# A change to a kernel

A Trainium2 kernel in raw Bass. Each change is traced through the code before it is run; then its result is given, and at the end why.

## The inputs

From the reference program:

~~~python
D_MODEL = 2048
BATCH = 1
SEQ = 256
DEPTH = 1
HEAD_DIM = 128
D_MIX = D_MODEL
N_MIX_HEADS = D_MIX // HEAD_DIM
RET_HEADS = N_MIX_HEADS // 4
GDN_HEADS = (N_MIX_HEADS - RET_HEADS) // 2
MOBA_HEADS = N_MIX_HEADS - RET_HEADS - GDN_HEADS
RET_W = RET_HEADS * HEAD_DIM
GDN_W = GDN_HEADS * HEAD_DIM
MOBA_W = MOBA_HEADS * HEAD_DIM
IN_WIDTH = 4 * RET_W + 4 * GDN_W + 2 * GDN_HEADS + 4 * MOBA_W
RET_CHUNK = 128
GDN_CHUNK = 64
GDN_CONV = 4
MOBA_BLOCK = 256
MOBA_TOP_K = 3
MOBA_Q_BLOCK = 64
RMS_EPS = 1e-6
kernel_name = 'hymba_style_retention_gdn_moba_block'
_drawn_inputs = setup_inputs
def setup_inputs(seed: int = 0) -> dict:
    key = jax.random.key(seed)
    ks = jax.random.split(key, 12)
    f32 = jnp.float32
    x = jax.random.normal(ks[0], (BATCH, SEQ, D_MODEL), f32)
    norm_w = 1.0 + 0.02 * jax.random.normal(ks[1], (DEPTH, D_MODEL), f32)
    w_in = jax.random.normal(ks[2], (DEPTH, D_MODEL, IN_WIDTH), f32) * D_MODEL ** -0.5
    conv_w = jax.random.normal(ks[3], (DEPTH, GDN_CONV, 3 * GDN_W), f32) * GDN_CONV ** -0.5
    a_log = jnp.log(jax.random.uniform(ks[4], (DEPTH, GDN_HEADS), f32, minval=1.0, maxval=16.0))
    dt = jnp.exp(jax.random.uniform(ks[5], (DEPTH, GDN_HEADS), f32,
                                    minval=math.log(1e-3), maxval=math.log(0.1)))
    dt_bias = dt + jnp.log(-jnp.expm1(-dt))
    ret_norm_w = 1.0 + 0.02 * jax.random.normal(ks[6], (DEPTH, RET_HEADS, HEAD_DIM), f32)
    gdn_norm_w = 1.0 + 0.02 * jax.random.normal(ks[7], (DEPTH, HEAD_DIM), f32)
    q_norm_w = 1.0 + 0.02 * jax.random.normal(ks[8], (DEPTH, HEAD_DIM), f32)
    k_norm_w = 1.0 + 0.02 * jax.random.normal(ks[9], (DEPTH, HEAD_DIM), f32)
    w_out = jax.random.normal(ks[10], (DEPTH, D_MIX, D_MODEL), f32) * D_MIX ** -0.5
    return {'x': x, 'norm_w': norm_w, 'w_in': w_in, 'conv_w': conv_w, 'a_log': a_log,
            'dt_bias': dt_bias, 'ret_norm_w': ret_norm_w, 'gdn_norm_w': gdn_norm_w,
            'q_norm_w': q_norm_w, 'k_norm_w': k_norm_w, 'w_out': w_out}
def setup_inputs(seed=0):
    import zlib
    import numpy as np
    out = dict(_drawn_inputs(seed))
    spreads = {}
    factors = {'norm_w': 3.392, 'ret_norm_w': 8.0, 'gdn_norm_w': 8.0, 'q_norm_w': 8.0, 'k_norm_w': 8.0}
    for name, (base, spread) in spreads.items():
        noise = np.random.default_rng([zlib.crc32(name.encode()), seed]).standard_normal(out[name].shape)
        drawn = base * np.exp(spread * noise) if base else spread * noise
        out[name] = jnp.asarray(drawn.astype(out[name].dtype))
    for name, factor in factors.items():
        out[name] = (out[name] * factor).astype(out[name].dtype)
    return out
~~~

## The kernel

This version passes the check below. Parts that the changes do not touch are left out, as marked.

~~~python
from contextlib import ExitStack
import numpy as np
import concourse.bass as bass
from concourse import mybir
F32 = mybir.dt.float32
F32R = mybir.dt.float32r
ALU = mybir.AluOpType
ACT = mybir.ActivationFunctionType
AX = mybir.AxisListType
P = 128
D = 2048
T = 256
C = T // P
KC = D // P
RET, GDN, MOBA = 4, 6, 6
# ... lines 16 to 20 left out
EPS = 1e-6
SCALE = float(P) ** -0.5
CONV = 4
PAD = CONV - 1
TK = 2
TPH = KC // TK
UPT = 4 * TK
HEADS = RET + GDN + MOBA
GROUPS = HEADS + D // 512
NRAW, NSPLIT, LEAD = 8, 4, 3
# ... lines 31 to 37 stand in the diff
K_FIRST = K_POW + 8
K_LEVEL = K_FIRST
K_DECAY = K_LEVEL + LEVELS * P
K_DIST = K_DECAY + RET * P
K_KDEC = K_DIST + 3 * P
K_QDEC = K_KDEC + RET
K_COLS = K_QDEC + RET
R_CONV = 0
R_NORM = R_CONV + CONV * 3 * GDN
R_RET = R_NORM + KC
R_GDN = R_RET + RET
# ... lines 49 to 62 stand in the diff
    t[:, K_ID:K_ID + P] = p == c
    t[:, K_UP:K_UP + P] = p <= c
    t[:, K_ONE:K_ONE + P] = 1
# ... lines 66 to 78 left out
def layer(nc, x, norm_w, w_in, conv_w, a_log, dt_bias, ret_norm_w, gdn_norm_w, q_norm_w, k_norm_w, w_out,
          table, out):
    ctx = ExitStack()
    with ctx:
        def sb(name, shape, dt=F32):
            return ctx.enter_context(nc.sbuf_tensor(name, shape, dt))
        sems = {}
        def S(name):
            if name not in sems:
                sems[name] = ctx.enter_context(nc.semaphore(name))
            return sems[name]
# ... lines 90 to 92 left out
        hT = sb("hT", [P, KC, 2, T], F32R)
        yT = sb("yT", [P, KC, 2, T], F32R)
        cst = sb("cst", [P, K_COLS])
        prow = sb("prow", [R_ROWS, P])
        pcol = sb("pcol", [P, R_ROWS])
        raw = sb("raw", [P, 2, 4, PAD + T])
        ev_lo = sb("ev_lo", [P, 4, T])
        cv = sb("cv", [P, 2 * 3 * T])
        th = sb("th", [P, 2 * 3 * T])
        kq = sb("kq", [P, 2, C, 2, P])
        sq = sb("sq", [P, 2, C, 2, P])
# ... lines 104 to 106 left out
        ee = sb("ee", [P, 4, P])
        er = sb("er", [P, 4, P])
# ... lines 109 to 115 left out
        v0 = sb("v0", [P, 2, P])
        v0s = sb("v0s", [P, 2, P])
        v1 = sb("v1", [P, 2, P])
        st = sb("st", [P, 2, P])
        os_ = sb("os", [P, 2, C, P])
        on = sb("on", [P, 2, C, P])
        yf = sb("yf", [P, 2, T])
# ... lines 123 to 127 left out
        sm = sb("sm", [P, 128])
        pj = [ctx.enter_context(nc.psum_tensor(f"pj{s}", [P, 512], F32)) for s in range(4)]
        mx = [ctx.enter_context(nc.psum_tensor(f"mx{s}", [P, 512], F32)) for s in range(4)]
        ident = cst[:, K_ID:K_ID + P]
# ... lines 132 to 138 stand in the diff
        def chunk_in(h, s, c):
            return raw[:, h, s, PAD + c * P:PAD + (c + 1) * P]
        def lo_count(n, vec):
            v = n // TPH * len(VEC_LO) + sum(q < n % TPH for q in VEC_LO)
            return v if vec else n - v
        def wait_lo(eng, n):
            if n % TPH in VEC_LO:
                eng.wait_ge(S("lo_vec"), lo_count(n + 1, True))
# ... lines 147 to 159 left out
        def low_part(eng, n, name):
            eng.wait_ge(S("hi_done"), n + 1)
            eng.tensor_tensor(w_lo[:, n % NSPLIT, :], w_raw[:, n % NRAW, :],
                              w_hi[:, n % NSPLIT, :].bitcast(F32), ALU.subtract).then_inc(S(name), 1)
# ... lines 164 to 172 stand in the diff
                rows = slice(q * TK * P, (q + 1) * TK * P)
# ... lines 174 to 180 stand in the diff
                    heads = {"gdn": GDN, "ret": RET, "moba": MOBA}[kind]
                    col = {"gdn": GDN_COL, "ret": RET_COL, "moba": MOBA_COL}[kind]
                    h = 2 * j + group % 2
# ... lines 184 to 186 left out
                    for k in range(TK):
                        sp.dma_start(dst[:, k], src[:, k]).then_inc(S(f"w_in{n % NRAW}"), 16)
# ... lines 189 to 199 left out
            for n in range(TILES):
# ... lines 201 to 205 left out
                if n == NRAW // 2 - 1:
                    sp.dma_start(cst[:, K_FIRST:], table[:, K_FIRST:]).then_inc(S("cst_in2"), 16)
            load_x(6)
# ... lines 209 to 214 stand in the diff
            act.dma_start(prow[R_Q:R_K, :], q_norm_w).then_inc(S("param_in3"), 16)
            act.dma_start(prow[R_K:R_ROWS, :], k_norm_w).then_inc(S("param_in4"), 16)
            act.dma_start(wab[:, :, :], w_in[0, :, AB_COL:AB_COL + AB].rearrange("(k p) c -> p k c", p=P)).then_inc(S("wab_in"), 16)
            act.dma_start(bias[:, 0, :], a_log[0:1, :].broadcast_to([P, GDN])).then_inc(S("bias_in"), 16)
            act.dma_start(bias[:, 1, :], dt_bias[0:1, :].broadcast_to([P, GDN])).then_inc(S("bias_in1"), 16)
            def high_part(n):
                act.wait_ge(S(f"w_in{n % NRAW}"), 16 * TK * (n // NRAW + 1))
                if n >= NSPLIT:
                    wait_used(act, n - NSPLIT)
                act.activation(w_hi[:, n % NSPLIT, :], w_raw[:, n % NRAW, :], ACT.Copy).then_inc(S("hi_done"), 1)
# ... lines 225 to 233 left out
            def advance(u):
                for v in range(pos[0], min(u, 64 * GROUPS)):
                    if evacuated(v):
                        evacuate_low(*evacuated(v))
                    if v % UPT == 0 and v // UPT + LEAD < TILES:
                        high_part(v // UPT + LEAD)
                    if v > 64 * HEADS and v % 64 == 0:
                        send(2 * (v // 64 - HEADS) - 2)
# ... lines 242 to 264 stand in the diff
            act.wait_ge(S("negabs_z"), 1)
# ... lines 266 to 271 stand in the diff
            def gate_tanh(p):
                act.wait_ge(S("evac"), 8 * (p + 1))
                if p:
                    act.wait_ge(S("yf_done"), p)
                act.activation(zg[:, :, :], raw[:, :, 3, PAD:], ACT.Tanh, scale=0.5).then_inc(S("tanh_z"), 1)
# ... lines 277 to 290 stand in the diff
                act.wait_ge(S("conv_v"), 2 * j + 2)
                act.activation(th3[:, :, 2], cv3[:, :, 2], ACT.Tanh, scale=0.5).then_inc(S("tanh_v"), 1)
                advance(U["gram"])
                act.wait_ge(S("g_norm"), j + 1)
                act.activation(ktok[:, :, :], mx[3][:, 0:2 * P].rearrange("p (h c) -> p h c", h=2), ACT.Copy).then_inc(S("ktok"), 1)
                advance(U["vtok"])
                act.wait_ge(S("vtok"), j + 1)
                act.wait_ge(S("g_scalars"), j + 1)
                for n in range(4):
                    act.activation(vr[:, n, :], mx[2][:, n * P:(n + 1) * P], ACT.Copy,
                                   scale=sm[:, 40 + n:41 + n]).then_inc(S("vr"), 1)
# ... lines 302 to 307 left out
                act.activation(v0[:, :, :], mx[3][:, 0:2 * P].rearrange("p (h c) -> p h c", h=2), ACT.Copy).then_inc(S("v0"), 1)
                advance(U["s1"])
                act.wait_ge(S("s1_psum"), j + 1)
                act.activation(st[:, :, :], mx[1][:, 0:2 * P].rearrange("p (h c) -> p h c", h=2), ACT.Copy).then_inc(S("st"), 1)
                advance(U["v1"])
                act.wait_ge(S("v1_psum"), j + 1)
                act.activation(v1[:, :, :], mx[1][:, 2 * P:4 * P].rearrange("p (h c) -> p h c", h=2), ACT.Copy).then_inc(S("v1"), 1)
                advance(U["o"])
# ... lines 316 to 323 stand in the diff
                    act.wait_ge(S("os_sq"), 4 * p + n) if 4 * p + n else None
                    act.activation(xs[:, 0, :], os_[:, n // 2, n % 2, :], ACT.Square,
                                   accum_out=sm[:, 48 + n:49 + n]).then_inc(S("os_sq"), 1)
# ... lines 327 to 332 stand in the diff
                act.activation(vr[:, :, :], four(mx[1][:, :]), ACT.Copy).then_inc(S("r_vr"), 1)
                for h in range(2):
                    act.activation(ktok[:, h, :], mx[2][:, h * P:(h + 1) * P], ACT.Copy,
                                   scale=cst[:, K_KDEC + 2 * j + h:K_KDEC + 2 * j + h + 1]).then_inc(S("r_ktok"), 1)
                advance(U["s1"])
                act.wait_ge(S("r_s1_psum"), j + 1)
                act.activation(st[:, :, :], mx[3][:, 0:2 * P].rearrange("p (h c) -> p h c", h=2), ACT.Copy).then_inc(S("r_st"), 1)
                advance(U["o"])
                act.wait_ge(S("o_psum"), p + 1)
                act.activation(os_[:, :, :, :], mx[2][:, :].rearrange("p (h c e) -> p h c e", h=2, c=C), ACT.Copy).then_inc(S("os"), 1)
                squares(p)
                advance(U["tr"])
                split_y(p, Y_BLOCK["ret"] + 2 * j)
            def mix_moba(p, j, base):
                U = {k: base + v for k, v in U_MOBA.items()}
# ... lines 348 to 353 stand in the diff
                act.activation(vr[:, :, :], four(mx[1][:, :]), ACT.Copy).then_inc(S("m_vr"), 1)
                advance(U["score"])
                act.wait_ge(S("score"), j + 1)
                for h in range(2):
                    for c in range(C):
                        a, b = (0, P) if c == 0 else (P, 3 * P)
                        act.activation(lg[:, h, a:b], mx[(0, 3)[h]][:, a:b], ACT.Copy,
                                       scale=sm[:, 64 + 4 * h + c:65 + 4 * h + c]).then_inc(S("m_lg"), 1)
                for n in range(4):
# ... lines 363 to 365 left out
                    act.activation(pr[:, h, a:b], lg[:, h, a:b], ACT.Exp, bias=sm[:, 72 + n:73 + n],
                                   accum_out=sm[:, 76 + n:77 + n]).then_inc(S("m_exp"), 1)
# ... lines 368 to 382 left out
        def _(pool):
            pos = [0]
            def advance(u):
                for v in range(pos[0], min(u, 64 * GROUPS)):
                    n = v // UPT + LEAD
                    if v % UPT == 0 and n < TILES and n % TPH not in VEC_LO:
                        low_part(pool, n, "lo_pool")
                pos[0] = max(pos[0], u)
            def power(dst, src, n):
                return pool.tensor_tensor(sm[:, dst:dst + n], sm[:, src:src + n], cst[:, K_POW:K_POW + n], ALU.pow)
            pool.memset(raw[:, :, :, 0:PAD], 0.0).then_inc(S("pad_zero"), 1)
            pool.wait_ge(S("cst_in"), 16)
            pool.wait_ge(S("ms_done"), 1)
            power(6, 4, 2).then_inc(S("rstd_done"), 1)
# ... lines 397 to 461 stand in the diff
            for p, (kind, j) in enumerate(PAIRS):
                {"gdn": mix_gdn, "ret": mix_ret, "moba": mix_moba}[kind](p, j, 128 * (p + 1))
# ... lines 464 to 466 left out
        def _(dve):
# ... lines 468 to 472 left out
                dve.tensor_tensor(raw[:, g % 2, s, PAD:], pj[s][:, 0:T], ev_lo[:, s, :], ALU.add).then_inc(S("evac"), 1)
            def residual(n):
# ... lines 475 to 479 left out
                dve.tensor_tensor(sq[:, n % 2].rearrange("p c k t -> p (c k t)"), pj[n % 4][:, :],
                                  cv[:, (n % 3) * 512:(n % 3 + 1) * 512], ALU.add).then_inc(S("out_ready"), 1)
            def advance(u):
                for v in range(pos[0], min(u, 64 * GROUPS)):
                    if evacuated(v):
                        evacuate(*evacuated(v))
                    n = v // UPT + LEAD
                    if v % UPT == 0 and n < TILES and n % TPH in VEC_LO:
                        low_part(dve, n, "lo_vec")
                    if v > 64 * HEADS and v % 64 == 0:
# ... lines 490 to 513 stand in the diff
                ins.then_inc(S("ab_step"), 1)
                dve.wait_ge(S("ab_step"), steps[0])
            def over_chunks(ap):
                return ap.unsqueeze(1).broadcast_to([P, C, GDN])
# ... lines 518 to 531 left out
            link(dve.tensor_tensor(ab[:, A_T2], ab[:, A_T2], ab[:, A_L], ALU.add))
            link(dve.scalar_tensor_tensor(ab[:, A_T2], ab[:, A_Z], 0.0, ab[:, A_T2], ALU.max, ALU.add))
            dve.wait_ge(S("expa_done"), 1)
            link(dve.tensor_tensor(ab[:, A_T2], ab[:, A_T2], over_chunks(sm[:, 16:16 + GDN]), ALU.mult))
# ... lines 536 to 541 stand in the diff
            dve.tensor_tensor(ab[:, A_T2, 0, :], mx[1][:, C * GDN:(C + 1) * GDN], ab[:, A_GC, 0, :], ALU.subtract).then_inc(S("gc_done"), 1)
            dve.wait_ge(S("egc_done"), 2)
            link(dve.tensor_scalar(ab[:, A_NEGC], ab[:, A_EGC], -1.0, None, ALU.mult))
            dve.tensor_tensor(sm[:, 22:23], pcol[:, R_Q:R_Q + 1], pcol[:, R_K:R_K + 1], ALU.mult).then_inc(S("wqk0"), 1)
            dve.wait_ge(S("wqk0"), 1)
            dve.tensor_scalar(sm[:, 23:24], sm[:, 22:23], SCALE, None, ALU.mult).then_inc(S("wqk"), 1)
            dve.tensor_scalar(sm[:, 96:96 + RET + 1], pcol[:, R_RET:R_GDN + 1], 0.5, None, ALU.mult).then_inc(S("halfw"), 1)
# ... lines 549 to 551 left out
            def rms_factor(p, gdn):
                dve.wait_ge(S("os_sq"), 4 * p + 4)
                if gdn:
                    dve.tensor_tensor(sm[:, 104:108], sm[:, 48:52], sm[:, 112:116], ALU.mult).then_inc(S("o_ms0"), 1)
                    dve.wait_ge(S("o_ms0"), p + 1)
                    dve.tensor_scalar(sm[:, 52:56], sm[:, 104:108], EPS, None, ALU.add).then_inc(S("o_ms"), 1)
                    dve.wait_ge(S("o_pow"), p + 1)
                    dve.tensor_tensor(sm[:, 60:64], sm[:, 56:60], sm[:, 108:112], ALU.mult).then_inc(S("o_fac"), 1)
                else:
# ... lines 561 to 566 stand in the diff
                def tap(h, s, k):
                    return pcol[:, R_CONV + k * 3 * GDN + s * GDN + 2 * j + h:][:, 0:1]
                def conv(h, s, name):
                    at = {0: 1, 1: 0, 2: 2}[s]
                    dst = cv3[:, h, at]
                    dve.wait_ge(S("evac"), 8 * p + 4 * h + s + 1)
                    ins = dve.tensor_scalar(dst, raw[:, h, s, 0:T], tap(h, s, 0), None, ALU.mult)
                    for k in range(1, CONV):
                        conv_step[0] += 1
                        ins.then_inc(S("conv_step"), 1)
                        dve.wait_ge(S("conv_step"), conv_step[0])
# ... lines 578 to 583 stand in the diff
                    dve.tensor_scalar(dd[:, n, :], mx[2][:, n * P:(n + 1) * P], ab[:, A_NGC, c, 2 * j + h:2 * j + h + 1], 0.0,
                                      ALU.add, ALU.min).then_inc(S("clip_done"), 1)
# ... lines 586 to 589 left out
                for h in range(2):
                    dve.wait_ge(S("tanh_kq"), 2 * j + h + 1)
                    dve.wait_ge(S("conv_kq"), 2 * j + h + 1)
                    for i in range(2):
                        dve.scalar_tensor_tensor(kq[:, h, :, i, :], th3[:, h, i].rearrange("p (c t) -> p c t", c=C), 1.0,
                                                 cv3[:, h, i].rearrange("p (c t) -> p c t", c=C), ALU.add, ALU.mult).then_inc(S("silu_kq"), 1)
# ... lines 596 to 601 stand in the diff
                advance(U["gram"])
                dve.wait_ge(S("gram"), j + 1)
                dve.tensor_scalar(sm[:, 24:32], mx[3][:, 2 * P:2 * P + 8], 4 * EPS, None, ALU.add).then_inc(S("g_norm"), 1)
                dve.wait_ge(S("g_pow"), j + 1)
# ... lines 606 to 611 stand in the diff
                dve.scalar_tensor_tensor(sm[:, 112:116], sm[:, 108:112], 1.0 / P, sm[:, 108:112], ALU.mult, ALU.mult).then_inc(S("g_q2"), 1)
                for h in range(2):
                    dve.tensor_tensor(sm[:, 44 + 2 * h:46 + 2 * h], rk[:, 2 * h:2 * h + 2], ab[:, A_BETA, :, 2 * j + h], ALU.mult).then_inc(S("g_b"), 1)
                    dve.tensor_tensor(sm[:, 116 + h:117 + h], rk[:, 2 * h:2 * h + 1], ab[:, A_ELAST, 0, 2 * j + h:2 * j + h + 1], ALU.mult).then_inc(S("g_el"), 1)
                dve.wait_ge(S("g_b"), 2 * j + 2)
                dve.tensor_tensor(gt[:, :, :], ident.unsqueeze(1).broadcast_to([P, 4, P]),
                                  sm[:, 44:48].unsqueeze(2).broadcast_to([P, 4, P]), ALU.mult).then_inc(S("gt"), 1)
                dve.wait_ge(S("er2"), j + 1)
# ... lines 620 to 640 left out
                for h in range(2):
                    dve.scalar_tensor_tensor(vr[:, 2 * h + 1, :], mx[0][:, h * P:(h + 1) * P], ab[:, A_NEGC, 1, 2 * j + h:2 * j + h + 1],
                                             vr[:, 2 * h + 1, :], ALU.mult, ALU.add).then_inc(S("vr1"), 1)
                advance(U["o"])
                dve.wait_ge(S("os"), p + 1)
                for h in range(2):
                    ins = dve.scalar_tensor_tensor(os_[:, h, 1, :], mx[0][:, (2 + h) * P:(3 + h) * P], ab[:, A_EGC, 1, 2 * j + h:2 * j + h + 1],
# ... lines 648 to 655 stand in the diff
                for h in range(2):
                    ins = dve.scalar_tensor_tensor(yf[:, h, :], psum[:, h * T:(h + 1) * T], weights[h], zg[:, h, :], ALU.mult, ALU.mult)
                    if h == 1:
                        ins.then_inc(S("yf_done"), 1)
# ... lines 660 to 665 stand in the diff
                for h in range(2):
                    dec = cst[:, K_DECAY + (2 * j + h) * P:K_DECAY + (2 * j + h + 1) * P].unsqueeze(1).broadcast_to([P, C, P])
                    dve.tensor_tensor(aT[:, 2 * h:2 * h + 2, :], mx[0][:, h * T:(h + 1) * T].rearrange("p (c t) -> p c t", c=C), dec,
                                      ALU.mult).then_inc(S("r_at"), 1)
                advance(U["o"])
                dve.wait_ge(S("os"), p + 1)
# ... lines 672 to 677 left out
                advance(U["tr"])
                gated_pair(p, mx[0], [sm[:, 96 + 2 * j + h:97 + 2 * j + h] for h in range(2)])
# ... lines 680 to 685 stand in the diff
                dve.wait_ge(S("m_nrm"), j + 1)
                dve.tensor_scalar(sm[:, 80:88], mx[3][:, 0:8], 1.0 / P, EPS, ALU.mult, ALU.add).then_inc(S("m_norm"), 1)
                advance(U["bc"])
                dve.wait_ge(S("m_bc"), j + 1)
                for h in range(2):
                    dve.scalar_tensor_tensor(vT[:, h, :], raw[:, h, 1, PAD:], sm[:, 23:24], mx[2][:, h * T:(h + 1) * T], ALU.mult, ALU.mult).then_inc(S("knT"), 1)
                advance(U["score"])
                for h in range(2):
# ... lines 694 to 696 left out
                    dve.scalar_tensor_tensor(lg[:, h, :], cst[:, K_DIST:K_DIST + 3 * P], slope, lg[:, h, :], ALU.mult, ALU.add).then_inc(S("m_alibi"), 1)
                    dve.wait_ge(S("m_alibi"), 2 * j + h + 1)
                    for c in range(C):
# ... lines 700 to 707 stand in the diff
                advance(U["o"])
                dve.wait_ge(S("otr"), p + 1)
# ... lines 710 to 721 left out
        def _(pe):
            pos = [0]
            def unit(v):
# ... lines 725 to 729 left out
                lo = w_lo[:, n % NSPLIT, :].rearrange("p (k c) -> p k c", k=TK)
                if g < HEADS:
# ... lines 732 to 737 stand in the diff
                    def low(**kw):
                        return pe.matmul(pj[s][:, 0:T], lo[:, k, cols], hT[:, kc, 0, :], **kw)
# ... lines 740 to 748 left out
                else:
                    k, c, half = r // 4, r // 2 % 2, r % 2
                    kc = (t % TPH) * TK + k
                    first, last = kc == 0, kc == KC - 1
# ... lines 753 to 775 left out
            def stream(u):
                for v in range(pos[0], min(u, 64 * GROUPS)):
                    unit(v)
                pos[0] = max(pos[0], u)
            pe.wait_ge(S("cst_in"), 16)
# ... lines 781 to 797 stand in the diff
                for k in range(KC):
                    for i, (a, w) in enumerate(((0, wab_hi), (1, wab_hi), (0, wab_lo))):
# ... lines 800 to 806 stand in the diff
            pe.matmul(mx[1][:, C * GDN:(C + 1) * GDN], ones, ab[:, A_G, 0, :], start=True, stop=True).then_inc(S("cum_psum"), 1)
            def mix_gdn(p, j, base):
# ... lines 809 to 819 stand in the diff
                pe.wait_ge(S("silu_kq"), 4 * j + 4)
                for h in range(2):
                    for c in range(C):
# ... lines 823 to 825 left out
                pe.wait_ge(S("sq"), 2 * j + 2)
                for h in range(2):
                    for c in range(C):
                        for i in range(2):
                            at = 2 * P + 4 * h + 2 * c + i
# ... lines 831 to 885 left out
                pe.wait_ge(S("v0"), j + 1)
                pe.wait_ge(S("v1"), j + 1)
                for h in range(2):
# ... lines 889 to 896 stand in the diff
                    ins = pe.transpose(bank[:, n * P:(n + 1) * P], on[:, n // 2, n % 2, :], ident)
# ... lines 898 to 903 stand in the diff
                for h in range(2):
                    for c in range(C):
# ... lines 906 to 930 left out
            def mix_moba(p, j, base):
                U = {k: base + v for k, v in U_MOBA.items()}
                pr = th[:, 6 * P:12 * P].rearrange("p (h c) -> p h c", h=2)
                pt = [kq[:, h].rearrange("p c k t -> p (c k t)") for h in range(2)]
# ... lines 935 to 947 left out
                for n in range(4):
                    at = 64 + 4 * (n // 2) + 2 + n % 2
# ... lines 950 to 996 left out
~~~

## The check

Each version is built for the chip and then run in the instruction-level simulator with its race detector on. The run must end, and the outputs must be finite and agree with the reference within bounds. A version can fail by a data race, a semaphore race, a deadlock, NaN or inf, wrong values, a read of memory that it has not written, or a refusal by the build. The simulator fills memory that was never written with NaN and refuses most reads of bytes that still belong to an earlier tile.

## Change 1, to the kernel above

~~~diff
--- before.py
+++ after.py
@@ -31,7 +31,7 @@
 TILES = GROUPS * TPH
 PAIRS = [("gdn", 0), ("gdn", 1), ("gdn", 2), ("ret", 0), ("ret", 1), ("moba", 0), ("moba", 1), ("moba", 2)]
 Y_BLOCK = {"ret": 0, "gdn": RET, "moba": RET + GDN}
-VEC_LO = (3, 7)
+VEC_LO = (1, 3, 5, 7)
 LEVELS = 7
 K_ID, K_UP, K_ONE = 0, P, 2 * P
 K_POW = 3 * P
@@ -49,14 +49,15 @@
 R_Q = R_GDN + 1
 R_K = R_Q + 1
 R_ROWS = R_K + 1
-U_GDN = {"gram": 30, "vtok": 34}
+U_GDN = {"gram": 30, "vtok": 33}
 for _l in range(LEVELS):
-    U_GDN[f"x{_l}"] = 38 + 10 * _l
-    U_GDN[f"y{_l}"] = 41 + 10 * _l
-    U_GDN[f"t{_l}"] = 44 + 10 * _l
-U_GDN.update(v0=105, s1=108, ks=111, v1=115, o=119, tr=124)
-U_RET = {"gram": 6, "s1": 12, "qs": 18, "o": 18, "tr": 36}
-U_MOBA = {"nrm": 6, "bc": 14, "score": 22, "pt": 40, "o": 48}
+    U_GDN[f"x{_l}"] = 40 + 10 * _l
+    U_GDN[f"y{_l}"] = 43 + 10 * _l
+    U_GDN[f"t{_l}"] = 47 + 10 * _l
+U_GDN.update(v0=107, s1=111, ks=115, v1=119, o=123)
+U_TAIL = 4
+U_RET = {"gram": 8, "s1": 14, "qs": 20, "o": 20, "tr": 38}
+U_MOBA = {"nrm": 8, "bc": 16, "score": 22, "pt": 40, "o": 48}
 def constants():
     t = np.zeros((P, K_COLS), np.float64)
     p, c = np.arange(P)[:, None], np.arange(P)[None, :]
@@ -132,7 +133,12 @@
         upper = cst[:, K_UP:K_UP + P]
         ones = cst[:, K_ONE:K_ONE + P]
         x_sb = w_raw[:, NRAW // 2:, :].rearrange("p a n -> p (a n)").rearrange("p (c n) -> p c n", c=C)
-        xn = cv[:, :], th[:, :]
+        junk_a, junk_v = kq[:, :].rearrange("p h c k t -> p (h c k t)"), sq[:, :].rearrange("p h c k t -> p (h c k t)")
+        rstd_row = yf[:, 0, :]
+        def h_tmp(k, n=1):
+            buf = (cv, th)[k // 2 % 6 // 3]
+            at = k // 2 % 3 * 512 + k % 2 * T
+            return buf[:, at:at + n * T]
         def four(ap):
             return ap.rearrange("p (n c) -> p n c", c=P)
         A_G, A_BETA, A_GC, A_NGC, A_EGC, A_NEGC, A_GL, A_Z, A_E, A_U, A_L, A_T1, A_T2, A_T3, A_ELAST, A_TB = range(16)
@@ -164,9 +170,8 @@
         block = ctx.enter_context(nc.Block())
         @block.sync
         def _(sp):
+            sp.dma_start(cst[:, 0:K_FIRST], table[:, 0:K_FIRST]).then_inc(S("cst_in"), 16)
             sp.dma_start(x_sb[:, 0, :], x[0, 0:P, :]).then_inc(S("x0_in"), 16)
-            sp.dma_start(prow[R_NORM:R_RET, :], norm_w[0].rearrange("(k p) -> k p", p=P)).then_inc(S("norm_in"), 16)
-            sp.dma_start(cst[:, 0:K_FIRST], table[:, 0:K_FIRST]).then_inc(S("cst_in"), 16)
             sp.dma_start(x_sb[:, 1, :], x[0, P:T, :]).then_inc(S("x1_in"), 16)
             def load(n):
                 group, q = n // TPH, n % TPH
@@ -174,7 +179,7 @@
                 if n >= NRAW:
                     wait_lo(sp, n - NRAW)
                 elif n >= NRAW // 2:
-                    sp.wait_ge(S("hT_psum"), KC)
+                    sp.wait_ge(S("hT_psum"), 8)
                 dst = w_raw[:, n % NRAW, :].rearrange("p (k n) -> p k n", k=TK)
                 if group < HEADS:
                     kind, j = PAIRS[group // 2]
@@ -209,6 +214,7 @@
             load_x(7)
         @block.scalar
         def _(act):
+            act.dma_start(prow[R_NORM:R_RET, :], norm_w[0].rearrange("(k p) -> k p", p=P)).then_inc(S("norm_in"), 16)
             act.dma_start(prow[R_CONV:R_NORM, :], conv_w[0].rearrange("j (t c) -> (j t) c", c=P)).then_inc(S("param_in"), 16)
             act.dma_start(prow[R_RET:R_GDN, :], ret_norm_w[0]).then_inc(S("param_in1"), 16)
             act.dma_start(prow[R_GDN:R_Q, :], gdn_norm_w).then_inc(S("param_in2"), 16)
@@ -242,23 +248,26 @@
                         send(2 * (v // 64 - HEADS) - 1)
                 pos[0] = max(pos[0], u)
             act.wait_ge(S("x0_in"), 16)
-            act.activation(xn[0][:, 0:1024], x_sb[:, 0, 0:1024], ACT.Square, accum_out=sm[:, 0:1]).then_inc(S("ss_done"), 1)
-            act.activation(xn[1][:, 0:1024], x_sb[:, 0, 1024:], ACT.Square, accum_out=sm[:, 1:2]).then_inc(S("ss_done"), 1)
+            act.activation(junk_a,
+                           x_sb[:, 0, 0:1024], ACT.Square, accum_out=sm[:, 0:1]).then_inc(S("ss_act"), 1)
             act.wait_ge(S("x1_in"), 16)
-            act.wait_ge(S("ss_done"), 2)
-            act.activation(xn[0][:, 0:1024], x_sb[:, 1, 0:1024], ACT.Square, accum_out=sm[:, 2:3]).then_inc(S("ss_done"), 1)
-            act.activation(xn[1][:, 0:1024], x_sb[:, 1, 1024:], ACT.Square, accum_out=sm[:, 3:4]).then_inc(S("ss_done"), 1)
-            for n in range(LEAD):
-                high_part(n)
+            act.wait_ge(S("ss_act"), 1)
+            act.activation(junk_a, x_sb[:, 1, 0:1024], ACT.Square, accum_out=sm[:, 2:3]).then_inc(S("ss_act"), 1)
+            high_part(0)
+            for k in range(KC):
+                act.wait_ge(S("h_tmp"), k // 2 + 1)
+                act.activation(hT[:, k, 0, :], h_tmp(k), ACT.Copy,
+                               scale=pcol[:, R_NORM + k:R_NORM + k + 1]).then_inc(S("h_hi"), 1)
+                if k == 1 or k == 3:
+                    high_part(k // 2 + 1)
+                if k % 2 and k >= 5:
+                    advance(UPT * (k // 2 - 1))
             act.wait_ge(S("wab_in"), 16)
             act.activation(wab_hi[:, :, :], wab[:, :, :], ACT.Copy).then_inc(S("wab_hi_done"), 1)
-            act.wait_ge(S("pcol_done"), 1)
-            for k in range(KC):
-                act.wait_ge(S("hT_psum"), k + 1)
-                act.activation(hT[:, k, 0, :], (pj + mx)[k % 8][:, 0:T], ACT.Copy,
-                               scale=pcol[:, R_NORM + k:R_NORM + k + 1]).then_inc(S("h_hi"), 1)
+            advance(64)
             act.wait_ge(S("bias_in"), 16)
             act.activation(sm[:, 16:16 + GDN], bias[:, 0, :], ACT.Exp).then_inc(S("expa_done"), 1)
+            advance(65)
             act.wait_ge(S("ab_psum"), 1)
             act.activation(ab[:, A_TB], mx[0][:, 0:2 * AB].rearrange("p (c h) -> p c h", c=C)[:, :, GDN:], ACT.Tanh,
                            scale=0.5).then_inc(S("tanh_b"), 1)
@@ -266,6 +275,7 @@
             act.activation(ab[:, A_E], ab[:, A_T1], ACT.Exp).then_inc(S("exp_z"), 1)
             act.wait_ge(S("one_plus"), 1)
             act.activation(ab[:, A_L], ab[:, A_U], ACT.Ln).then_inc(S("ln_u"), 1)
+            advance(90)
             act.wait_ge(S("gc_done"), 1)
             act.activation(ab[:, A_EGC], ab[:, A_GC], ACT.Exp).then_inc(S("egc_done"), 1)
             act.activation(ab[:, A_ELAST, 0, :], ab[:, A_T2, 0, :], ACT.Exp).then_inc(S("egc_done"), 1)
@@ -277,14 +287,21 @@
             def split_y(p, y0):
                 act.wait_ge(S("yf_done"), p + 1)
                 act.activation(yT[:, y0:y0 + 2, 0, :], yf[:, :, :], ACT.Copy).then_inc(S("y_hi"), 1)
+            def tail(p):
+                if p and PAIRS[p - 1][0] == "gdn":
+                    split_y(p - 1, Y_BLOCK["gdn"] + 2 * PAIRS[p - 1][1])
             def mix_gdn(p, j, base):
                 U = {k: base + v for k, v in U_GDN.items()}
-                advance(base + 12)
+                advance(base + 1)
+                tail(p)
                 th3, cv3 = (b[:, :].rearrange("p (h s t) -> p h s t", h=2, s=3) for b in (th, cv))
                 for h in range(2):
-                    advance(base + 12 + 6 * h)
+                    advance(base + 10 + 8 * h)
                     act.wait_ge(S("conv_kq"), 2 * j + h + 1)
                     act.activation(th3[:, h, 0:2], cv3[:, h, 0:2], ACT.Tanh, scale=0.5).then_inc(S("tanh_kq"), 1)
+                for h in range(2):
+                    act.wait_ge(S("silu_kq"), 4 * j + 2 * h + 2)
+                    act.activation(sq[:, h], kq[:, h], ACT.Square).then_inc(S("sq"), 1)
                 gate_tanh(p)
                 act.wait_ge(S("clip_done"), 4 * (j + 1))
                 act.activation(ee[:, :, :], dd[:, :, :], ACT.Exp).then_inc(S("exp_decay"), 1)
@@ -316,8 +333,6 @@
                 act.wait_ge(S("o_psum"), p + 1)
                 act.activation(os_[:, :, :, :], mx[2][:, :].rearrange("p (h c e) -> p h c e", h=2, c=C), ACT.Copy).then_inc(S("os"), 1)
                 squares(p)
-                advance(U["tr"])
-                split_y(p, Y_BLOCK["gdn"] + 2 * j)
             def squares(p):
                 act.wait_ge(S("os_full"), p + 1)
                 for n in range(4):
@@ -327,6 +342,7 @@
             def mix_ret(p, j, base):
                 U = {k: base + v for k, v in U_RET.items()}
                 advance(base + 1)
+                tail(p)
                 gate_tanh(p)
                 advance(U["gram"])
                 act.wait_ge(S("r_vtok"), j + 1)
@@ -348,6 +364,10 @@
                 lg = th[:, 0:6 * P].rearrange("p (h c) -> p h c", h=2)
                 pr = th[:, 6 * P:12 * P].rearrange("p (h c) -> p h c", h=2)
                 advance(base + 1)
+                for h in range(2):
+                    act.wait_ge(S("evac"), 8 * p + 4 * h + 2)
+                    act.activation(sq[:, h].rearrange("p c k t -> p (c k t)").rearrange("p (s t) -> p s t", s=2),
+                                   raw[:, h, 0:2, PAD:], ACT.Square).then_inc(S("m_sq"), 1)
                 gate_tanh(p)
                 advance(U["nrm"])
                 act.wait_ge(S("m_vtok"), j + 1)
@@ -397,65 +417,43 @@
             for n in range(LEAD):
                 if n not in VEC_LO:
                     low_part(pool, n, "lo_pool")
+            advance(56)
             pool.wait_ge(S("wab_hi_done"), 1)
             pool.tensor_tensor(wab_lo[:, :, :], wab[:, :, :], wab_hi[:, :, :].bitcast(F32), ALU.subtract).then_inc(S("wab_lo_done"), 1)
             def split_y(p, y0):
                 pool.wait_ge(S("y_hi"), p + 1)
                 pool.tensor_tensor(yT[:, y0:y0 + 2, 1, :], yf[:, :, :], yT[:, y0:y0 + 2, 0, :].bitcast(F32),
                                    ALU.subtract).then_inc(S("y_lo"), 1)
+            def tail(p):
+                if p and PAIRS[p - 1][0] == "gdn":
+                    split_y(p - 1, Y_BLOCK["gdn"] + 2 * PAIRS[p - 1][1])
             def rms_power(p):
                 pool.wait_ge(S("o_ms"), p + 1)
                 power(56, 52, 4).then_inc(S("o_pow"), 1)
             def mix_gdn(p, j, base):
                 U = {k: base + v for k, v in U_GDN.items()}
-                advance(base + 12)
-                for h in range(2):
-                    pool.wait_ge(S("silu_kq"), 4 * j + 2 * h + 2)
-                    pool.tensor_tensor(sq[:, h], kq[:, h], kq[:, h], ALU.mult).then_inc(S("sq"), 1)
+                advance(base + 1)
+                tail(p)
                 advance(U["gram"])
                 pool.wait_ge(S("g_norm"), j + 1)
                 power(32, 24, 8).then_inc(S("g_pow"), 1)
-                pool.wait_ge(S("exp_decay"), j + 1)
-                pool.tensor_tensor(er[:, :, :], ee[:, :, :], upper.unsqueeze(1).broadcast_to([P, 4, P]), ALU.mult).then_inc(S("er1"), 1)
-                pool.wait_ge(S("er1"), j + 1)
-                pool.wait_ge(S("g_pow"), j + 1)
-                pool.tensor_tensor(ee[:, :, :], er[:, :, :],
-                                   sm[:, 32:40].rearrange("p (n k) -> p n k", k=2)[:, :, 0:1].broadcast_to([P, 4, P]),
-                                   ALU.mult).then_inc(S("er2"), 1)
                 for l in range(LEVELS):
                     advance(U[f"x{l}"])
                 advance(U["o"])
                 rms_power(p)
-                pool.wait_ge(S("o_fac"), p + 1)
-                pool.tensor_tensor(on[:, :, :, :].rearrange("p h c e -> p (h c) e"), os_[:, :, :, :].rearrange("p h c e -> p (h c) e"),
-                                   sm[:, 60:64].unsqueeze(2).broadcast_to([P, 4, P]), ALU.mult).then_inc(S("on"), 1)
-                advance(U["tr"])
-                split_y(p, Y_BLOCK["gdn"] + 2 * j)
             def mix_ret(p, j, base):
                 U = {k: base + v for k, v in U_RET.items()}
+                advance(base + 1)
+                tail(p)
                 advance(U["o"])
                 rms_power(p)
-                pool.wait_ge(S("o_fac"), p + 1)
-                pool.tensor_tensor(on[:, :, :, :].rearrange("p h c e -> p (h c) e"), os_[:, :, :, :].rearrange("p h c e -> p (h c) e"),
-                                   sm[:, 60:64].unsqueeze(2).broadcast_to([P, 4, P]), ALU.mult).then_inc(S("on"), 1)
                 advance(U["tr"])
                 split_y(p, Y_BLOCK["ret"] + 2 * j)
             def mix_moba(p, j, base):
                 U = {k: base + v for k, v in U_MOBA.items()}
-                for h in range(2):
-                    pool.wait_ge(S("evac"), 8 * p + 4 * h + 2)
-                    pool.tensor_tensor(sq[:, h].rearrange("p c k t -> p (c k t)").rearrange("p (s t) -> p s t", s=2),
-                                       raw[:, h, 0:2, PAD:], raw[:, h, 0:2, PAD:], ALU.mult).then_inc(S("m_sq"), 1)
                 advance(U["nrm"])
                 pool.wait_ge(S("m_norm"), j + 1)
                 power(64, 80, 8).then_inc(S("m_pow"), 1)
-                advance(U["score"])
-                for n in range(4):
-                    h, c = n // 2, n % 2
-                    a, b = (0, P) if c == 0 else (P, 3 * P)
-                    pr = th[:, 6 * P:12 * P].rearrange("p (h c) -> p h c", h=2)
-                    pool.wait_ge(S("m_rec"), j + 1)
-                    pool.tensor_scalar(pr[:, h, a:b], pr[:, h, a:b], sm[:, 88 + n:89 + n], None, ALU.mult).then_inc(S("m_prob"), 1)
                 advance(U["o"])
                 split_y(p, Y_BLOCK["moba"] + 2 * j)
             advance(128)
@@ -490,24 +488,46 @@
                         residual(2 * (v // 64 - HEADS) - 2)
                         residual(2 * (v // 64 - HEADS) - 1)
                 pos[0] = max(pos[0], u)
+            for c in range(C):
+                dve.wait_ge(S(f"x{c}_in"), 16)
+                if c:
+                    dve.wait_ge(S("ss_vec"), c)
+                dve.scalar_tensor_tensor(junk_v, x_sb[:, c, 1024:], 1.0, x_sb[:, c, 1024:], ALU.mult, ALU.mult,
+                                         accum_out=sm[:, 2 * c + 1:2 * c + 2]).then_inc(S("ss_vec"), 1)
+            dve.wait_ge(S("params_psum"), 1)
+            dve.tensor_copy(pcol[:, :], mx[3][:, 0:R_ROWS]).then_inc(S("pcol_done"), 1)
+            dve.wait_ge(S("ss_vec"), C)
+            dve.wait_ge(S("ss_act"), C)
+            halves = sm[:, 0:4].rearrange("p (c h) -> p c h", h=2)
+            dve.tensor_tensor(sm[:, 8:10], halves[:, :, 0], halves[:, :, 1], ALU.add).then_inc(S("ss2"), 1)
+            dve.wait_ge(S("ss2"), 1)
+            dve.tensor_scalar(sm[:, 4:6], sm[:, 8:10], 1.0 / D, EPS, ALU.mult, ALU.add).then_inc(S("ms_done"), 1)
+            dve.wait_ge(S("rstd_psum"), 1)
+            dve.tensor_copy(rstd_row, mx[3][:, 0:T]).then_inc(S("rstd_row"), 1)
+            dve.wait_ge(S("rstd_row"), 1)
+            def norm_two(b):
+                dve.wait_ge(S("hT_psum"), b + 1)
+                if b >= 6:
+                    dve.wait_ge(S("h_hi"), 2 * (b - 6) + 2)
+                    dve.wait_ge(S("h_lo"), 2 * (b - 6) + 2)
+                dve.tensor_tensor(h_tmp(2 * b, 2).rearrange("p (k t) -> p k t", k=2),
+                                  (pj + mx)[b][:, :].rearrange("p (k t) -> p k t", k=2),
+                                  rstd_row.unsqueeze(1).broadcast_to([P, 2, T]), ALU.mult).then_inc(S("h_tmp"), 1)
+            for b in range(4):
+                norm_two(b)
+            for k in range(KC):
+                dve.wait_ge(S("h_hi"), k + 1)
+                dve.scalar_tensor_tensor(hT[:, k, 1, :], h_tmp(k), pcol[:, R_NORM + k:R_NORM + k + 1],
+                                         hT[:, k, 0, :].bitcast(F32), ALU.mult, ALU.subtract).then_inc(S("h_lo"), 1)
+                if k == 1:
+                    low_part(dve, 1, "lo_vec")
+                if k % 2 and k // 2 + 4 < 8:
+                    norm_two(k // 2 + 4)
+                if k % 2:
+                    advance(UPT * (k // 2))
+            advance(66)
             dve.wait_ge(S("cst_in"), 16)
             dve.wait_ge(S("cst_in2"), 16)
-            dve.wait_ge(S("ss_done"), 4)
-            dve.tensor_tensor(sm[:, 8:10], sm[:, 0:4].rearrange("p (c h) -> p c h", h=2)[:, :, 0],
-                              sm[:, 0:4].rearrange("p (c h) -> p c h", h=2)[:, :, 1], ALU.add).then_inc(S("ss2"), 1)
-            dve.wait_ge(S("ss2"), 1)
-            dve.tensor_scalar(sm[:, 4:6], sm[:, 8:10], 1.0 / D, EPS, ALU.mult, ALU.add).then_inc(S("ms_done"), 1)
-            dve.wait_ge(S("params_psum"), 1)
-            dve.tensor_copy(pcol[:, :], mx[3][:, 0:R_ROWS]).then_inc(S("pcol_done"), 1)
-            dve.wait_ge(S("rstd_done"), 1)
-            for c in range(C):
-                dve.tensor_scalar(x_sb[:, c, :], x_sb[:, c, :], sm[:, 6 + c:7 + c], None, ALU.mult).then_inc(S("xn_done"), 1)
-            for k in range(KC):
-                dve.wait_ge(S("h_hi"), k + 1)
-                if k == 0:
-                    dve.wait_ge(S("pcol_done"), 1)
-                dve.scalar_tensor_tensor(hT[:, k, 1, :], (pj + mx)[k % 8][:, 0:T], pcol[:, R_NORM + k:R_NORM + k + 1],
-                                         hT[:, k, 0, :].bitcast(F32), ALU.mult, ALU.subtract).then_inc(S("h_lo"), 1)
             steps = [0]
             def link(ins):
                 steps[0] += 1
@@ -536,6 +556,7 @@
             dve.tensor_scalar(ab[:, A_G], ab[:, A_T2], -1.0, None, ALU.mult).then_inc(S("g_done"), 1)
             dve.wait_ge(S("tanh_b"), 1)
             dve.tensor_scalar(ab[:, A_BETA], ab[:, A_TB], 0.5, 0.5, ALU.mult, ALU.add).then_inc(S("beta_done"), 1)
+            advance(90)
             dve.wait_ge(S("cum_psum"), 1)
             link(dve.tensor_copy(ab[:, A_GC], mx[1][:, 0:C * GDN].rearrange("p (c h) -> p c h", c=C)))
             link(dve.tensor_scalar(ab[:, A_NGC], ab[:, A_GC], -1.0, None, ALU.mult))
@@ -561,6 +582,12 @@
                     dve.tensor_scalar(sm[:, 52:56], sm[:, 48:52], 1.0 / P, EPS, ALU.mult, ALU.add).then_inc(S("o_ms"), 1)
                     dve.wait_ge(S("o_pow"), p + 1)
                     dve.tensor_copy(sm[:, 60:64], sm[:, 56:60]).then_inc(S("o_fac"), 1)
+                dve.wait_ge(S("o_fac"), p + 1)
+                dve.tensor_tensor(on[:, :, :, :].rearrange("p h c e -> p (h c) e"), os_[:, :, :, :].rearrange("p h c e -> p (h c) e"),
+                                  sm[:, 60:64].unsqueeze(2).broadcast_to([P, 4, P]), ALU.mult).then_inc(S("on"), 1)
+            def tail(p):
+                if p and PAIRS[p - 1][0] == "gdn":
+                    gated_pair(p - 1, mx[3], [sm[:, 96 + RET:97 + RET]] * 2)
             def mix_gdn(p, j, base):
                 U = {k: base + v for k, v in U_GDN.items()}
                 th3, cv3 = (b[:, :].rearrange("p (h s t) -> p h s t", h=2, s=3) for b in (th, cv))
@@ -578,6 +605,7 @@
                         ins = dve.scalar_tensor_tensor(dst, raw[:, h, s, k:k + T], tap(h, s, k), dst, ALU.mult, ALU.add)
                     return ins
                 advance(base + 1)
+                tail(p)
                 dve.wait_ge(S("gcb"), j + 1)
                 for n in range(4):
                     h, c = n // 2, n % 2
@@ -596,6 +624,8 @@
                 for h in range(2):
                     conv(h, 2, "v").then_inc(S("conv_v"), 1)
                 gate(p)
+                dve.wait_ge(S("exp_decay"), j + 1)
+                dve.tensor_tensor(er[:, :, :], ee[:, :, :], upper.unsqueeze(1).broadcast_to([P, 4, P]), ALU.mult).then_inc(S("er1"), 1)
                 dve.wait_ge(S("tanh_v"), j + 1)
                 dve.wait_ge(S("conv_v"), 2 * j + 2)
                 dve.scalar_tensor_tensor(vT[:, :, :], th3[:, :, 2], 1.0, cv3[:, :, 2], ALU.add, ALU.mult).then_inc(S("silu_v"), 1)
@@ -606,6 +636,8 @@
                 rk = sm[:, 32:40].rearrange("p (n k) -> p n k", k=2)[:, :, 0]
                 rq = sm[:, 32:40].rearrange("p (n k) -> p n k", k=2)[:, :, 1]
                 nk = sm[:, 24:32].rearrange("p (n k) -> p n k", k=2)[:, :, 0]
+                dve.wait_ge(S("er1"), j + 1)
+                dve.tensor_tensor(ee[:, :, :], er[:, :, :], rk.unsqueeze(2).broadcast_to([P, 4, P]), ALU.mult).then_inc(S("er2"), 1)
                 dve.scalar_tensor_tensor(sm[:, 40:44], nk, 0.5, rk, ALU.mult, ALU.mult).then_inc(S("g_scalars"), 1)
                 dve.tensor_scalar(sm[:, 108:112], rq, SCALE, None, ALU.mult).then_inc(S("g_q"), 1)
                 dve.wait_ge(S("g_q"), j + 1)
@@ -648,8 +680,6 @@
                                                    os_[:, h, 1, :], ALU.mult, ALU.add)
                 ins.then_inc(S("os_full"), 1)
                 rms_factor(p, True)
-                advance(U["tr"])
-                gated_pair(p, mx[3], [sm[:, 96 + RET:97 + RET]] * 2)
             def gated_pair(p, psum, weights):
                 dve.wait_ge(S("otr"), p + 1)
                 dve.wait_ge(S("zg"), p + 1)
@@ -660,6 +690,7 @@
             def mix_ret(p, j, base):
                 U = {k: base + v for k, v in U_RET.items()}
                 advance(base + 1)
+                tail(p)
                 gate(p)
                 advance(U["gram"])
                 dve.wait_ge(S("r_gram"), j + 1)
@@ -680,6 +711,7 @@
             def mix_moba(p, j, base):
                 U = {k: base + v for k, v in U_MOBA.items()}
                 lg = th[:, 0:6 * P].rearrange("p (h c) -> p h c", h=2)
+                pr = th[:, 6 * P:12 * P].rearrange("p (h c) -> p h c", h=2)
                 advance(base + 1)
                 gate(p)
                 advance(U["nrm"])
@@ -700,8 +732,14 @@
                         a, b = (0, P) if c == 0 else (P, 3 * P)
                         n = 2 * h + c
                         dve.tensor_reduce(sm[:, 72 + n:73 + n], lg[:, h, a:b], AX.X, ALU.max, negate=True).then_inc(S("m_max"), 1)
-                dve.wait_ge(S("m_exp"), 4 * j + 4)
-                dve.reciprocal(sm[:, 88:92], sm[:, 76:80]).then_inc(S("m_rec"), 1)
+                for h in range(2):
+                    dve.wait_ge(S("m_exp"), 4 * j + 2 * h + 2)
+                    dve.reciprocal(sm[:, 88 + 2 * h:90 + 2 * h], sm[:, 76 + 2 * h:78 + 2 * h]).then_inc(S("m_rec"), 1)
+                    dve.wait_ge(S("m_rec"), 2 * j + h + 1)
+                    for c in range(C):
+                        a, b = (0, P) if c == 0 else (P, 3 * P)
+                        n = 2 * h + c
+                        dve.tensor_scalar(pr[:, h, a:b], pr[:, h, a:b], sm[:, 88 + n:89 + n], None, ALU.mult).then_inc(S("m_prob"), 1)
                 advance(U["pt"])
                 dve.wait_ge(S("pt_psum"), 2 * j + 2)
                 dve.tensor_copy(kq[:, 1].rearrange("p c k t -> p (c k t)")[:, 0:3 * P], mx[0][:, 0:3 * P]).then_inc(S("pt_v"), 1)
@@ -732,6 +770,10 @@
                     s, k = r // TK, r % TK
                     kc = (t % TPH) * TK + k
                     first, last = kc == 0, kc == KC - 1
+                    if first and g == 0:
+                        pe.wait_ge(S("h_tmp"), s + 1)
+                    if g == 0 and s == 0:
+                        pe.wait_ge(S("h_lo"), kc + 1)
                     if first and g:
                         pe.wait_ge(S("evac"), 4 * (g - 1) + s + 1)
                     cols = slice(s * P, (s + 1) * P)
@@ -781,17 +823,27 @@
             for name in ("param_in", "norm_in", "param_in1", "param_in2", "param_in3", "param_in4"):
                 pe.wait_ge(S(name), 16)
             pe.transpose(mx[3][:, 0:R_ROWS], prow[:, :], ident[0:R_ROWS, 0:R_ROWS]).then_inc(S("params_psum"), 1)
-            for k in range(KC):
-                if k == 0:
-                    pe.wait_ge(S("xn_done"), 2)
-                if k == 7:
-                    pe.wait_ge(S("pcol_done"), 1)
-                if k >= 8:
-                    pe.wait_ge(S("h_lo"), k - 7)
-                for c in range(C):
-                    ins = pe.transpose((pj + mx)[k % 8][:, c * P:(c + 1) * P], x_sb[:, c, k * P:(k + 1) * P], ident)
-                ins.then_inc(S("hT_psum"), 1)
-            pe.wait_ge(S("h_lo"), KC)
+            def x_blocks(b, c):
+                for k in range(2 * b, 2 * b + 2):
+                    ins = pe.transpose((pj + mx)[b][:, k % 2 * T + c * P:k % 2 * T + (c + 1) * P],
+                                       x_sb[:, c, k * P:(k + 1) * P], ident)
+                return ins
+            pe.wait_ge(S("x0_in"), 16)
+            for b in range(7):
+                x_blocks(b, 0)
+            pe.wait_ge(S("x1_in"), 16)
+            for b in range(7):
+                x_blocks(b, 1).then_inc(S("hT_psum"), 1)
+            pe.wait_ge(S("pcol_done"), 1)
+            pe.wait_ge(S("rstd_done"), 1)
+            for c in range(C):
+                ins = pe.matmul(mx[3][:, c * P:(c + 1) * P], sm[:, 6 + c:7 + c].broadcast_to([P, P]), ident, start=True, stop=True)
+            ins.then_inc(S("rstd_psum"), 1)
+            pe.wait_ge(S("rstd_row"), 1)
+            x_blocks(7, 0)
+            x_blocks(7, 1).then_inc(S("hT_psum"), 1)
+            stream(64)
+            pe.wait_ge(S("h_tmp"), 8)
             pe.wait_ge(S("wab_lo_done"), 1)
             for c in range(C):
                 tok = slice(c * P, (c + 1) * P)
@@ -800,7 +852,7 @@
                         ins = pe.matmul(mx[0][:, c * AB:(c + 1) * AB], hT[:, k, a, tok], w[:, k, :],
                                         start=k == 0 and i == 0, stop=k == KC - 1 and i == 2)
             ins.then_inc(S("ab_psum"), 1)
-            stream(24)
+            stream(88)
             pe.wait_ge(S("g_done"), 1)
             for c in range(C):
                 pe.matmul(mx[1][:, c * GDN:(c + 1) * GDN], upper, ab[:, A_G, c, :], start=True, stop=True)
@@ -809,11 +861,14 @@
                 U = {k: base + v for k, v in U_GDN.items()}
                 stream(base + 1)
                 pe.wait_ge(S("egc_done"), 2)
+                if p:
+                    pe.wait_ge(S("os"), p)
                 for n in range(4):
                     h, c = n // 2, n % 2
                     ins = pe.matmul(mx[2][:, n * P:(n + 1) * P], ab[:, A_GC, c, 2 * j + h:2 * j + h + 1].broadcast_to([P, P]), ident,
                                     start=True, stop=True)
                 ins.then_inc(S("gcb"), 1)
+                tail(p, base)
                 stream(U["gram"])
                 if p:
                     pe.wait_ge(S("yf_done"), p)
@@ -889,8 +944,10 @@
                     for c, v in enumerate((v0, v1)):
                         ins = pe.matmul(mx[2][:, (2 * h + c) * P:(2 * h + c + 1) * P], aT[:, 2 * h + c, :], v[:, h, :], start=True, stop=True)
                 ins.then_inc(S("o_psum"), 1)
-                stream(U["tr"])
-                out_transposes(p, mx[3])
+            def tail(p, base):
+                if p and PAIRS[p - 1][0] == "gdn":
+                    stream(base + U_TAIL)
+                    out_transposes(p - 1, mx[3])
             def out_transposes(p, bank):
                 pe.wait_ge(S("on"), p + 1)
                 for n in range(4):
@@ -898,6 +955,7 @@
                 ins.then_inc(S("otr"), 1)
             def mix_ret(p, j, base):
                 U = {k: base + v for k, v in U_RET.items()}
+                tail(p, base)
                 stream(U["gram"])
                 pe.wait_ge(S("evac"), 8 * p + 8)
                 pe.wait_ge(S("yf_done"), p)
~~~

### Trace

**1. Hunks, in order.**
- `VEC_LO` becomes (1,3,5,7): `lo_vec`, `lo_pool`. The U tables shift, and gdn loses `tr`.
- `junk_a`=kq, `junk_v`=sq, `rstd_row`=yf[:,0], `h_tmp` lies in cv/th.
- sync: `cst_in` moves first, the norm load goes to ACT, loads 4 to 7 wait `hT_psum` 8.
- ACT prologue: `ss_act`, a new hT loop, advances to 64, 65 and 90. ACT takes the gdn and moba squares.
- Pool loses er, ee, on, sq and the probability scaling.
- DVE gains half the sums of squares, `norm_two`, er/ee, `on` and probabilities.
- The gdn tail moves into the next pair on all four engines.
- PE: x is transposed unnormalised into eight banks, rstd is broadcast through mx[3], stream(64) then stream(88), and a wait on `os` precedes gcb.

**2. Layout of h_tmp.** `buf = (cv, th)[k // 2 % 6 // 3]`, `at = k // 2 % 3 * 512 + k % 2 * T`. k=0 gives cv 0:256, k=5 cv 1280:1536, k=6 th 0, k=11 th 1280, k=12 cv 0 again. Each buffer has 1536 columns, so this fits. Reuse at b=6 waits `h_hi` 2 and `h_lo` 2, and at b=7 waits 4 and 4. Calls b=4..7 occur after k=1,3,5,7, so `h_lo` has then been issued 6 times for b=6 and 8 for b=7. Closed.

**3. Values.** `x_blocks` puts block k of chunk c at `k % 2 * T + c * P`. The rstd matmul has lhsT `sm[:, 6+c]` broadcast, so out[m,n] = sum_p rstd[p]·ident[p,n] = rstd[n], the per-token row needed. hi is h_tmp·norm_w rounded to F32R, and lo is the same product minus hi. Correct algebra.

**4. mx[3] in the prologue.** Parameters go to cols 0:95 and DVE copies them under `params_psum`. PE waits `pcol_done`, writes rstd, DVE copies under `rstd_psum`, and PE waits `rstd_row` before `x_blocks(7, 0)`. Every PE-to-DVE handover in this bank has a semaphore. The other seven banks are handed over by `hT_psum` b+1, with chunk 0 issued earlier on PE; the Trainium skill says matmuls complete in program order.

**5. Does any reader of pcol lack a wait?** ACT's first use follows `h_tmp` 1. That follows `rstd_psum`, which PE issues after `pcol_done`. DVE itself waits `rstd_psum`. Ordered.

**6. Sums of squares.** ACT writes sm 0 and 2, DVE writes sm 1 and 3. Each junk buffer is rewritten only after a wait on its own first write (`ss_act` 1, `ss_vec` 1). `halves` is read after both reach 2. x_sb lies in w_raw slots 4 to 7. Loads 4 to 7 wait `hT_psum` 8, which lies behind `rstd_row` and hence behind all squares. The `accum_out` on `scalar_tensor_tensor` is a new form. The Trainium skill describes DVE accumulator output in general and not this builder's argument; nothing printed contradicts it.

**7. PE group 0 against norm_two.** The first write to pj[s] waits `h_tmp` s+1, and that bank's reader is `norm_two(s)`. For s=0 each unit also waits `h_lo` kc+1. With k inner and s outer, r=0,1 cover kc=2t and 2t+1 before s=1..3. hT hi is covered because `h_lo` follows `h_hi`. The ab matmuls in mx[0] wait `h_tmp` 8, so mx readers are done.

**8. Startup deadlock?** ACT issues high 0, then h_hi 1,2, high 1, h_hi 3,4, high 2, h_hi 5,6, high 3, then high 4 at k=7, 5 at k=9, 6 at k=11, 7 at k=13, 8 at k=15. DVE issues low 1 at k=1 (needs `hi_done` 2: available). At k=3, `advance(8)` does low 3 and needs `hi_done` 4. ACT reaches it needing only `h_tmp` 3, and four were issued up front. At k=7 DVE does low 5 and needs high 5, with ACT k=8,9 needing `h_tmp` 5 (b=4, issued at k=1) and used(1), hence `h_lo` 4. At k=11 low 7 needs high 7: `h_tmp` 7 came at k=5, used(3) needs `h_lo` 8 and low 3. At k=15 low 9 needs high 9, from ACT `advance(64)`, which needs used(5), hence `h_lo` 12. `h_lo` 16 is already issued. No cycle.

**9. The rest of the prologue.** Pool does rstd, low 0, 2, then 4, 6, 8 by `advance(56)`, then wab_lo, whose `wab_hi_done` ACT gives before `advance(64)`. ACT `advance(65)` does high 11, needing used(7), which stream(64) supplies; DVE's low 11 in `advance(66)` follows. In stream(88) units 64..87 need tiles 8 to 10. Low 10 is Pool's at v=56 under `advance(128)`, not behind `g_done`. ACT's `advance(90)` does high 12, 13, 14 against used 8, 9, 10, exactly the tiles finished by unit 87. DVE issues `g_done` before its own `advance(90)`. The body of `evacuated` is left out; ret's `advance(base + 1)` followed by the `evac` 8(p+1) wait places all evacuations at or before the boundary.

**10. lo counts.** DVE order is 1,3,5,7,9,11,13. `lo_count` gives 4 per eight tiles plus the position, so for n=3 the vector wait is 2. Pool order is 0,2,4,6,8. Each semaphore has one incrementer.

**11. Deferred tail, pair 1.** PE: stream(257), wait `os` 1, gcb in mx[2], stream(260), wait `on` 1, transposes to mx[3], `otr` 1. `on` comes from DVE at the end of pair 0, before it waits `otr`. DVE's yf write gives `yf_done` 1, ACT splits and then passes `gate_tanh`'s `yf_done` wait. PE needs no tile made after v=base for units base..base+29. After `otr`, PE waits `yf_done` p before the next mx[3] work. Pair 3 (ret) has the same tail, and moba follows ret, so p=0..2 each get one tail.

**12. Can yf be overwritten while Pool still reads it?** gated_pair(p) waits only `otr` and `zg`. For gdn, Pool's split of p-1 precedes its `g_pow` in pair p, which DVE waits for. For ret it precedes `o_pow`. For moba it precedes `m_pow`, reached by DVE through `m_bc` if PE's bc uses those factors (lines left out). ACT's split precedes `tanh_z`. zg itself is protected because ACT and DVE both run the tail before the gate.

**13. os_, on and mx[0].** DVE now reads os_ and writes `on` after `o_fac`. PE's `on` wait comes before the next pair's products, so ACT's next os copy is ordered behind it. mx[0]'s last reader is DVE's `os_full`, before `on`. `on` is rewritten only after DVE waited `otr`.

**14. gdn decay and squares.** ACT: tanh_kq twice, `silu_kq` waits, sq, gate, `clip_done`, exp. DVE: clips, convs, silu, conv v, gate, then `exp_decay`. No DVE step before silu needs ACT beyond tanh_kq. ACT's `advance(base + 18)` needs used(base/8+1), units through base+15, inside PE's stream to base+30. ee is overwritten by er2 after `er1`, and rk is read after `g_pow`.

**15. moba probabilities.** `m_exp` 4j+2h+2 guards two exps and two sums. The reciprocal's `m_rec` counts 2j+h+1, and `m_prob` still gets four per pair. Pool's removed `advance(score)` is covered by its next advance to 48, with no wait on PE in between. ACT's squares keep the old `evac` thresholds.

**16. Weighing.** No fault is found. The riskiest access is PE overwriting pj[s] after raw x blocks and mx[3] with them, closed by `pe.wait_ge(S("h_tmp"), s + 1)` and `pe.wait_ge(S("rstd_row"), 1)`. The deferred tail closes by `yf_done`. Residual risk lies in the accumulator form and in left-out lines. The forecast is a pass.

Verdict before the run: it passes the check (chance of passing: 80 in 100).

### Result

The version passed the check.

## Why change 1 passed

A near version failed with a data race:

~~~text
PsumBankConflict: PSUM bank conflict (core 0): PE WRITE(mx2) and the earlier Activation READ(mx2) both use PSUM bank 6, partitions 0-31, and nothing orders them: the earlier instruction is Activation instruction #104 and engine PE is only synchronized with Activation instructions through #103.
Prior Instruction I-774 : ACT Activation wait:S[o_psum]>=1 out=[dt.float32@os_set:[[512, 128], [1, 512]]] in=[dt.float32@mx2_set:[[512, 128], [1, 512]], 0, 1, 0] func=ActivationFunctionType.Copy  update:S[os]++1
[cut]
~~~

From that version to this one:

~~~diff
--- before.py
+++ after.py
@@ -862,4 +862,6 @@
                 stream(base + 1)
                 pe.wait_ge(S("egc_done"), 2)
+                if p:
+                    pe.wait_ge(S("os"), p)
                 for n in range(4):
                     h, c = n // 2, n % 2
~~~

The risky place is mx[2] at a pair boundary. Its last use in a gdn pair is ACT's copy to `os_`, which waits `o_psum` and increments `os`. In the old code PE then ran `out_transposes` at the end of the pair. Its wait on `on` came after `os`, DVE's `os_full` and the scaling, so the next pair's gcb matmuls into mx[2] were ordered behind the copy.

The change moves that call into `tail(p, base)`, after gcb, so this protection arrives too late. `pe.wait_ge(S("egc_done"), 2)` is met once in the prologue and orders nothing per pair. The new `if p:` / `pe.wait_ge(S("os"), p)` restores the order: ACT adds one to `os` per earlier pair, so p=1 waits for 1 and p=2 for 2.

The near version lacks exactly these two lines. Its message names a PE write of mx2 and ACT's read with `wait:S[o_psum]>=1` and `update:S[os]++1`, the pair 0 copy, in bank 6 with nothing ordering them. The message does not print the PE instruction, but the printed code leaves only pair 1's gcb: it is PE's first write to mx[2] after the pair 0 products, and the two added lines stand directly before it.

The deciding rule is in the message and in the Trainium skill's PSUM page: two engines on one bank and quadrant must be ordered, since the chip raises a collision if they access it at the same time.

The trace in hindsight. The forecast was right. Step 11 holds the deciding fact, "wait `os` 1, gcb in mx[2]", but never names ACT's copy out of mx[2] as the access this wait protects. Step 13 follows `on`, `os_` and mx[0] only, and step 16 names other accesses as the riskiest. The real risk is therefore touched without being closed by its reason.

The recounted tile, `h_lo`, `hi_done` and `used` numbers hold.

Step 9 leans on the left-out body of `evacuated`, and step 12's moba case on the left-out bc lines. The pass settles in the simulator both of these and step 6's doubt about `accum_out` on `scalar_tensor_tensor`. It settles nothing about a chip, which was not run.

To carry over. When a block holding a semaphore wait is moved past the next writes to a PSUM bank, find the other engine's last read of that bank and check that a wait still stands before those writes. Check that its count rises with each pair, since a wait met once in the prologue does not cover the other engine's later reads.
